# A change to a kernel

A Trainium2 kernel in raw Bass. Each change is traced through the code before it is run; then its result is given, and at the end why.

## The inputs

From the reference program:

~~~python
D_MODEL = 1024
BATCH = 1
SEQ = 256
DEPTH = 1
CHUNK = 64
N_MEM = 256
EPS = 1e-6
NEG_INF = -1e30
N_NORMS = 6
BRANCH_DIM = D_MODEL // 2
N_BRANCH = 3
HEAD_DIM = 64
A_Q_HEADS = BRANCH_DIM // HEAD_DIM
A_KV_HEADS = 2
A_GROUP = A_Q_HEADS // A_KV_HEADS
A_Q_DIM = A_Q_HEADS * HEAD_DIM
A_KV_DIM = A_KV_HEADS * HEAD_DIM
WINDOW = 128
WINDOW_CHUNKS = WINDOW // CHUNK
ATT_BLOCK = 128
SGU_CHUNK = 128
SGU_GROUPS = 4
SGU_DIM = BRANCH_DIM
SGU_GROUP_DIM = SGU_DIM // SGU_GROUPS
POOL_WINDOWS = (2, 4, 8, 16)
POOL_GROUPS = 4
POOL_DIM = BRANCH_DIM
POOL_GROUP_DIM = POOL_DIM // POOL_GROUPS
IN_SIZES = (A_Q_DIM, A_KV_DIM, A_KV_DIM, SGU_DIM, SGU_DIM, POOL_DIM, N_BRANCH * D_MODEL)
IN_DIM = A_Q_DIM + 2 * A_KV_DIM + 2 * SGU_DIM + POOL_DIM + N_BRANCH * D_MODEL
MEM_HEADS = 4
MEM_HEAD_DIM = 128
MEM_DIM = MEM_HEADS * MEM_HEAD_DIM
D_FF = 4 * D_MODEL
DEPTH_2 = 2
N_A = DEPTH_2 // 2
N_B = DEPTH_2 - N_A
N_HEADS = D_MODEL // HEAD_DIM
N_META = 16
BLOCK = 128
CONV_WIDTH = 3
def setup_inputs(seed=0):
    out = dict(first_inputs(seed))
    for name, value in second_inputs(seed + 1).items():
        if name != "x":
            out[name + "_2"] = value
    return out
def setup_inputs(seed=0):
    import zlib
    import numpy as np
    out = dict(_drawn_inputs(seed))
    spreads = {}
    factors = {'attn_sinks': 8.0,
     'norm_mix_g_2': 5.196,
     'norm_ffn_g_2': 4.959,
     'ffn_conv_b_2': 8.0,
     'rw_w1_2': 8.0,
     'rw_w2_2': 8.0,
     'rw_a0_2': 4.356,
     'rw_a1_2': 4.645,
     'rw_a2_2': 4.725,
     'rw_lnx_g_2': 64.0,
     'rw_lnx_b_2': 64.0,
     'kv_norm_g_2': 26.658,
     'final_norm_g_2': 8.082}
    for name, (base, spread) in spreads.items():
        noise = np.random.default_rng([zlib.crc32(name.encode()), seed]).standard_normal(out[name].shape)
        drawn = base * np.exp(spread * noise) if base else spread * noise
        out[name] = __import__('jax').numpy.asarray(drawn.astype(out[name].dtype))
    for name, factor in factors.items():
        out[name] = (out[name] * factor).astype(out[name].dtype)
    return out
~~~

## The kernel

This version passes the check below. Parts that the changes do not touch are left out, as marked.

~~~python
from contextlib import ExitStack
import numpy as np
import concourse.bass as bass
from concourse import mybir
ALU = mybir.AluOpType
ACT = mybir.ActivationFunctionType
F32 = mybir.dt.float32
AX_X = mybir.AxisListType.X
P = 128
D = 1024
KT = D // P
S = 256
META = 16
L = S + META
# ... lines 15 to 19 left out
GB = 4
# ... lines 21 to 48 left out
def shape_constants():
# ... lines 50 to 76 left out
    at, n = {}, 0
    for k, v in parts.items():
        at[k] = (n, n + v.shape[1])
# ... lines 80 to 82 left out
class Chain:
    def __init__(self, eng, sem):
        self.eng, self.sem, self.n, self.loop = eng, sem, 0, None
    def __call__(self, ins):
        ins.then_inc(self.sem, 1)
        self.n += 1
        self.eng.wait_ge(self.sem, self.n if self.loop is None else self.loop * self.per + self.n)
    def enter(self, index, per):
        self.loop, self.per, self.base = index, per, self.n
    def leave(self, times):
        assert self.n - self.base == self.per, (self.n - self.base, self.per)
        self.loop, self.n = None, self.base + self.per * times
class Marks:
    def __init__(self, sem, names):
        self.sem, self.names, self.next = sem, names.split(), 0
    def reach(self, ins, name):
        assert self.names[self.next % len(self.names)] == name, (self.names[self.next], name)
        self.next += 1
        ins.then_inc(self.sem, 1)
    def wait(self, eng, name, it=None):
        n = self.names.index(name) + 1
        eng.wait_ge(self.sem, n if it is None else it * len(self.names) + n)
class Space:
    def __init__(self, tensor, width):
        self.t, self.width, self.at = tensor, width, 0
    def take(self, *dims):
        n = int(np.prod(dims))
        a = self.t[:, self.at:self.at + n]
        self.at += n
        assert self.at <= self.width, (self.at, self.width)
        if len(dims) == 2:
            return a.rearrange("p (a b) -> p a b", a=dims[0])
        if len(dims) == 4:
            return a.rearrange("p (a b c d) -> p a b c d", a=dims[0], b=dims[1], c=dims[2])
        if len(dims) == 3:
            return a.rearrange("p (a b c) -> p a b c", a=dims[0], b=dims[1])
        return a
def program(nc, stream, x_t, mem_t, meta_t, cols_d, consts_d, sinks_d, ws_t, b_sp, w_pool,
            w1_d, a1_d, g1_d, w2_d, a2_d, g2_d, out_t):
    with ExitStack() as ctx:
        def sem(name):
            return ctx.enter_context(nc.semaphore(name))
# ... lines 125 to 128 left out
        small = ctx.enter_context(nc.sbuf_tensor("small", [P, 64], F32))
# ... lines 130 to 132 left out
        arena = ctx.enter_context(nc.sbuf_tensor("arena", [P, width], F32))
        ps = ctx.enter_context(nc.psum_tensor("ps", [P, 8, 512], F32))
        def const(name, rows=P):
            a, b = CONST_AT[name]
            return consts[0:rows, a:b]
# ... lines 138 to 142 left out
        def over(a, n):
            return a.unsqueeze(1).to_broadcast([P, n, a.shape[1]])
        ident = const("ident")
        xr = res[:, :, META:L]
        one = Space(arena, width)
        eps_c = small[:, 0:1]
        gn_eps_c = small[:, 1:2]
        one_c = small[:, 2:3]
        sink_sb = small[:, 8:16]
        h = one.take(KT, S)
        qkv = one.take(N_QKV, S)
        su, sv = one.take(4, S), one.take(4, S)
        pcp = one.take(4, L)
        gates = one.take(24, S)
        sc1, sc0 = one.take(8, 2 * P), one.take(8, P)
        pt1, pt0 = one.take(2, 8, P), one.take(8, P)
        act_up = arena[:, one.at - 24 * S - 16 * P - 8 * P - 16 * P - 8 * P:one.at][:, 0:FF * S].rearrange(
# ... lines 160 to 168 stand in the diff
        memk, memv = one.take(4, S), one.take(2, 512)
        qm = one.take(4, S)
        om = su
        wst, wpl = one.take(4, P), one.take(4, P)
        bsp = one.take(512)
        tmp = one.take(4, S)
        msc = sc1
        mpt = pt1
        print("arena one", one.at, width)
# ... lines 178 to 182 left out
        ev = {}
# ... lines 184 to 191 left out
        mm_s, mm_m, mm_p, mm_n, mm_t, mm_tc, mm_o, mm_y = [sem("mem_" + s) for s in (
            "scores", "max", "exp", "norm", "turned", "turned_copied", "out", "done")]
        yg_done, res_up = sem("y_scaled"), sem("res_updated")
# ... lines 195 to 200 left out
        def arrived(eng, b, it=None):
            v = 16 * (b // RING + 1)
            eng.wait_ge(landed[b % RING], v if it is None else it * 16 + v)
        two = Space(arena, width)
        r_y, k2, vv, lw, bb, gg, kkn = [two.take(KT, L) for _ in range(7)]
# ... lines 206 to 218 stand in the diff
        def sq_blocks(buf, n):
            w = TW[n]
            return buf[0:w, 512 * n:512 * n + 4 * w].rearrange("p (a b) -> p a b", a=4)
        ar = two.take(2, 2, L)
        yy_at = two.at
        bt, kt_ = two.take(2, L), two.take(2, L)
        yy = arena[:, yy_at:yy_at + AW]
        exps = two.at
        cum, ep, en, epre = two.take(2, L), two.take(2, L), two.take(2, L), two.take(2, L)
        dg = arena[:, exps:exps + 2048].rearrange("p (c e j) -> p c e j", c=8, e=4)
        eh = two.take(2, S)
        wu_at = two.at
        bh, kh, vst = two.take(2, S), two.take(2, S), two.take(2, L)
        wu = arena[:, wu_at:wu_at + 12 * P].rearrange("p (n e j) -> p n e j", n=3, e=4)
        lev_at = two.at
        levs = [two.take(AW) for _ in LEVELS[1:]]
        pbuf = arena[:, lev_at:lev_at + 2048].rearrange("p (c e j) -> p c e j", c=8, e=4)
        gbuf = arena[:, lev_at + 2048:lev_at + 4096].rearrange("p (c e j) -> p c e j", c=8, e=4)
        s_at = two.at
        ab, tm, _ = two.take(AW), two.take(AW), two.take(9 * 256 - 2 * AW)
        states = arena[:, s_at:s_at + 9 * 256].rearrange("p (c e j) -> p c e j", c=9, e=4)
        tmt, rb, ak, rk = two.take(AW), two.take(AW), two.take(AW), two.take(AW)
        qq = ak
        vtk, bhk, khk = two.take(3, 2, P), two.take(2, 2, P), two.take(2, 2, P)
        rhs_ = two.take(3, 4, P)
        ecs = two.take(4, 8)
        print("two loop", two.at, width)
# ... lines 246 to 248 left out
        cu = three.take(4, L)
        act2 = three.take(F2, L)
        hq = three.take(KT, L)
# ... lines 252 to 261 stand in the diff
                     "sb_k", "sb_v", "sb_q", "sb_o", "ffb_up", "ffb_down"):
            ev[name] = sem("ev_" + name)
        ld_l = sem("ld_lora")
        mixed = sem("mixed")
        lora_mm, head_mm, lnx, y_root = sem("lora_mm"), sem("head_mm"), sem("lnx"), sem("y_root")
        pe2 = Marks(sem("time_mix_pe"), "w1 a1 g1 kk_sum rk_sum y_sum yv_sum")
        act2m = Marks(sem("time_mix_act"), "tw ta tg tg1 kk_root")
        dve2 = Marks(sem("time_mix_dve"), "kk_sq rk kk_floor kk_inv kkn mu yc_sq var y_inv")
        def tiles_of(m):
            return range(3) if 2 * m <= META else range(2)
        def top(n):
            return LEVELS[-1] if n < 2 else META // 2
        def per_level(*kinds):
            return " " + " ".join(f"{k}{m}_{n}" for m in LEVELS[1:] for k in kinds for n in tiles_of(m)) + " "
        rp = Marks(sem("chunk_pe"), "turned ends a0 a1 a2" + per_level("y", "u") +
                   "akv_0 akv_1 akv_2 wu_0 wu_1 wu_2 pg_0 pg_1 "
                   "s2 q_0 s3 q_1 s4 q_2 s5 s6 s7 s8 yo_0 yo_1 yo_2")
        ra = Marks(sem("chunk_act"), "exps vturned turned ab0 ab1 ab2" + per_level("y") +
                   "wu_0 wu_1 wu_2 g_0 g_1 q_0 q_1 q_2")
        rd = Marks(sem("chunk_dve"), "cum ar bk hats turned ends a0 t0_0 a1 t0_1 a2 t0_2" + per_level("t") +
# ... lines 282 to 292 stand in the diff
            return ps[:, n, 0:w]
        def second_sync(sp):
            sp.wait_ge(normed, 9)
            sp.dma_start(out_t, hf[:, :, META:L]).then_inc(stored, 16)
            sp.wait_ge(stored, 16)
        def second_tensor(pe, mm, tiles, total):
            pe.wait_ge(sqd, 9)
            total(6, xm[0], KT, L, "r1")
            pe.wait_ge(ld_l, 16 * 7)
# ... lines 302 to 307 left out
            lora_in(xm[0], w1s, 0, 64, 4, "w1", 1)
            lora_in(xm[1], a1s, 0, 64, 5, "a1", 2)
            pe.wait_ge(rooted, 9)
            lora_in(xm[2], g1s, 0, P, 6, None, 3)
            lora_in(xm[2], g1s, P, 160, 7, "g1", 3)
# ... lines 313 to 317 left out
            tiles("rw_r", FIRST["rw_r"], 8, xm[0], L)
            def lora_out(w, src, j0, w_b=None, src_b=None):
                for n in range(KT):
# ... lines 321 to 323 left out
                    last = mm(o, w[0:src.shape[0], n * P:(n + 1) * P], src, True, w_b is None)
# ... lines 325 to 327 left out
            act2m.wait(pe, "tg1")
# ... lines 329 to 356 left out
            with pe.Fori(0, 4) as it:
# ... lines 358 to 381 left out
            tiles("sb_v", FIRST["sb_v"], 8, hf, L)
            pe.wait_ge(ev["sb_v"], GB + 8)
            pe.wait_ge(normed, 7)
# ... lines 385 to 393 stand in the diff
            pe.wait_ge(sqd, 13)
            total(6, sqb, KT, L, "fin")
        def ffn_tensor(pe, mm, tiles, total, name, n_sq, n_normed):
# ... lines 397 to 414 left out
        def chunk_tensor(pe, mm, it):
            tr = nc.tensor.transpose
            def head(e):
                p, q = e // 2, e % 2
                return p, q, slice(64 * p, 64 * p + 64)
            rd.wait(pe, "ar", it)
            for n in range(2):
                for q in range(2):
                    tr(ps[:, 0, (2 * n + q) * P:(2 * n + q + 1) * P], ar[:, 0, q, n * P:(n + 1) * P], ident)
# ... lines 424 to 440 left out
            for n in range(3):
# ... lines 442 to 448 left out
                if n == 2:
                    take_wait(pe)
# ... lines 451 to 461 left out
            for li, m in enumerate(LEVELS[1:]):
                for n in tiles_of(m):
                    w = TW[n]
                    rd.wait(pe, "t0_2" if li == 0 and n == 0 else f"{prev}_{n}", it)
                    rl.wait(pe, f"x{m}_{n}", it)
                    if n == 2:
                        take_wait(pe)
# ... lines 469 to 472 left out
                for n in tiles_of(m):
                    w = TW[n]
                    ra.wait(pe, f"y{m}_{n}", it)
                    o2 = 64 if n == 2 else 0
                    if n == 2:
                        take_wait(pe)
# ... lines 479 to 485 left out
            for n in range(3):
                w = TW[n]
                rd.wait(pe, f"t{top(n)}_{n}", it)
                if n == 2:
                    take_wait(pe)
# ... lines 491 to 494 left out
            for n in range(3):
                w = TW[n]
                rd.wait(pe, f"akv_{n}", it)
                if n == 2:
                    take_wait(pe)
# ... lines 500 to 516 left out
            def state(c):
                rd.wait(pe, f"s{c - 1}", it)
                take_wait(pe)
# ... lines 520 to 522 left out
            def queries(n):
# ... lines 524 to 526 left out
                for e in range(4):
# ... lines 528 to 530 left out
                    last = mm(o, const("ident")[:, r], ar[:, 1, q, n * P:n * P + w], False, True)
# ... lines 532 to 548 left out
                        a1 = min(a0 + CH, w)
                        last = mm(ps[r, 5 + n, q * w + a0:q * w + a1], states[0:64, c, e, :],
                                  qb(n)[0:64, e, a0:a1], False, c == chunks[-1])
                rp.reach(last, f"yo_{n}")
# ... lines 553 to 599 stand in the diff
            act2m.reach(f(tw[0:64, :], ps[0:64, 4, 0:L], ACT.Tanh), "tw")
            pe2.wait(act, "a1")
            act2m.reach(cp(ta[0:64, :], ps[0:64, 5, 0:L]), "ta")
            pe2.wait(act, "g1")
            act2m.reach(f(tg0, ps[:, 6, 0:L], ACT.Sigmoid), "tg")
            act2m.reach(f(tg1[0:32, :], ps[0:32, 7, 0:L], ACT.Sigmoid), "tg1")
            for j in range(24):
                act.wait_ge(lora_mm, j + 1)
                n, src = j % 8, gps(4 + j % GB)
                if j < 8:
                    ins = f(lw[:, n, :], src, ACT.Sigmoid, bias=col("w0", n))
                elif j < 16:
                    ins = f(bb[:, n, :], src, ACT.Sigmoid, bias=col("a0", n))
                else:
                    ins = cp(gg[:, n, :], src)
# ... lines 615 to 617 left out
            with act.Fori(0, 4) as it:
# ... lines 619 to 621 left out
            for n in range(KT):
                act.wait_ge(ev["exp_kk"], GB + 16 + n + 1)
                ins = f(kkn[:, n, :], kkn[:, n, :], ACT.Identity, scale=col("lnx_g", n), bias=col("lnx_b", n))
                ins.then_inc(lnx, 1)
            act.wait_ge(ev["rw_o"], GB + 8)
            f(sqb, res[:], ACT.Square).then_inc(sqd, 1)
            ffn_scalar(act, f, root, "ffa", 0, 10)
# ... lines 629 to 637 stand in the diff
            act.wait_ge(ev["ffb_down"], GB + 8)
            f(sqb, res[:], ACT.Square).then_inc(sqd, 1)
            root(6, L, which=13)
        def ffn_scalar(act, f, root, name, layer, which):
# ... lines 642 to 646 left out
            def pair(m, it=None):
                for s in (2 * m, 2 * m + 1):
                    add = (lambda v: v) if it is None else (lambda v: it * 8 + v)
                    addp = (lambda v: v) if it is None else (lambda v: it * 4 + v)
                    act.wait_ge(used, add(b + s + 1))
                    act.wait_ge(ffm, addp(m0 + m + 1))
                    if it is None:
                        sc, bi = cols[:, wc + s:wc + s + 1], cols[:, bc + s:bc + s + 1]
                    else:
                        sc, bi = cols[:, bass.ds(it * 8 + (wc + s), 1)], cols[:, bass.ds(it * 8 + (bc + s), 1)]
                    f(cu[:, s % 4, :], gps(s % GB), ACT.Identity, scale=sc, bias=bi).then_inc(ffc, 1)
                act.wait_ge(ev[name + "_up"], add(GB + 2 * m + 1))
                f(cu[:, (2 * m) % 4, :], cu[:, (2 * m) % 4, :], ACT.Silu).then_inc(ffs, 1)
            with act.Fori(0, 5) as it:
# ... lines 661 to 664 left out
        def chunk_scalar(act, it):
            f, cp = nc.scalar.activation, nc.scalar.copy
            rd.wait(act, "cum", it)
            f(ep, cum, ACT.Exp)
            f(en, cum, ACT.Exp, scale=-1.0)
# ... lines 670 to 672 left out
            src = ps[:, 0, :].rearrange("p (n q r j) -> p n q r j", n=2, q=2, r=2)
            for n in range(2):
                for r in range(2):
                    cp(rhs_[:, n, 2 * r:2 * r + 2, 0:64], src[:, n, :, r, :])
# ... lines 677 to 687 left out
            for m in LEVELS[1:]:
                for n in tiles_of(m):
                    w = TW[n]
                    rp.wait(act, f"y{m}_{n}", it)
                    ra.reach(cp(sq_blocks(yy, n), ps[0:w, ybank[n], 0:4 * w].rearrange(
                        "p (a b) -> p a b", a=4)), f"y{m}_{n}")
# ... lines 694 to 699 left out
                rd.wait(act, f"p_{n}", it)
                ra.reach(cp(gbuf[0:64, 4 * n:4 * n + 4], ps[0:64, 4 * n:4 * n + 4, 256:512].rearrange(
                    "p c (e j) -> p c e j", e=4)), f"g_{n}")
            for n in range(3):
# ... lines 704 to 721 stand in the diff
            link(v.memset(hnp[:, :, 0:1], 0.0))
            hn = hnp[:, :, 1:L + 1]
            link(tt(hn, res[:], col_wide("mix_g", 0, KT, L), ALU.mult))
            normed_to(hn, 9, L, 4)
            dve.wait_ge(normed, 4)
            link(tt(xx, hnp[:, :, 0:L], hn, ALU.subtract))
            for j, (which, buf) in enumerate(((1, 0), (4, 1), (5, 2), (0, 0), (2, 1), (3, 2))):
                if j >= 3:
                    pe2.wait(dve, ("w1", "a1", "g1")[j - 3])
                for k in range(KT):
                    last = stt(out=xm[buf][:, k, :], in0=xx[:, k, :], scalar=col("rw_mix", 8 * which + k),
                               in1=hn[:, k, :], op0=ALU.mult, op1=ALU.add)
# ... lines 734 to 739 left out
            dve2.reach(tt(xx, kkn, kkn, ALU.mult), "kk_sq")
            dve.wait_ge(ev["lora"], GB + 16)
            link(stt(out=hnp[:, :, 0:L], in0=bb, scalar=-1.0, in1=col_wide("k_a", 0, KT, L), op0=ALU.add,
                     op1=ALU.mult))
            link(stt(out=k2, in0=hnp[:, :, 0:L], scalar=1.0, in1=k2, op0=ALU.add, op1=ALU.mult))
            link(tt(hnp[:, :, 0:L], r_y, k2, ALU.mult))
            dve2.reach(tt(hnp[:, :, 0:L], hnp[:, :, 0:L], col_wide("r_k", 0, KT, L), ALU.mult), "rk")
            link(ts(lw, lw, -float(np.exp(-0.5)), None, ALU.mult))
            take("rw_v", FIRST["rw_v"], 8, vv, L)
            pe2.wait(dve, "kk_sum")
            dve2.reach(ts(s16a[0:16, :], ps[0:16, 4, 0:L], 1e-24, None, ALU.max), "kk_floor")
            pe2.wait(dve, "rk_sum")
            link(cpv(s16b[0:16, :], ps[0:16, 5, 0:L]))
            act2m.wait(dve, "kk_root")
            dve2.reach(v.reciprocal(s16a[0:16, :], s16a[0:16, :]), "kk_inv")
            def heads_times(dst, src, name, mm0, op=ALU.mult, ext=None):
                for n in range(KT):
# ... lines 757 to 759 left out
                    tt(dst[:, n, :], src[:, n, :], gps(4 + n % GB), op).then_inc(ev[name], 1)
# ... lines 761 to 764 left out
            with dve.Fori(0, 4) as it:
                link.enter(it, CHUNK_LINKS)
                chunk_vector(dve, link, it, v, tt, stt, cpv)
                link.leave(4)
            rd.wait(dve, "yo_2", 3)
            pe2.wait(dve, "y_sum")
            dve2.reach(ts(s16a[0:16, :], ps[0:16, 4, 0:L], 1.0 / 64, None, ALU.mult), "mu")
            heads_times(kkn, r_y, "exp_kk", 8, ALU.subtract)
# ... lines 773 to 775 left out
            dve2.reach(ts(s16a[0:16, :], ps[0:16, 4, 0:L], 1.0 / 64, GN_EPS, ALU.mult, ALU.add), "var")
# ... lines 777 to 782 left out
            link(tt(kkn, kkn, r_y, ALU.add))
            tt(bb, kkn, gg, ALU.mult).then_inc(mixed, 1)
            def add_to_res(name, per):
                for j in range(KT):
                    dve.wait_ge(used, FIRST[name] + per * (j + 1))
                    tt(res[:, j, :], res[:, j, :], gps(j % GB), ALU.add).then_inc(ev[name], 1)
            add_to_res("rw_o", 1)
            ffn_vector(dve, link, tt, stt, normed_to, add_to_res, "ffa", 0, 10)
# ... lines 791 to 794 left out
            tt(hq, hq, over(rs[:, 0:L], KT), ALU.mult).then_inc(normed, 1)
            take("sb_k", FIRST["sb_k"], 8, kT, L)
            take("sb_v", FIRST["sb_v"], 8, vT, L)
# ... lines 798 to 808 stand in the diff
            link(tt(hf, res[:], col_wide("fin_g", 0, KT, L), ALU.mult))
            normed_to(hf, 13, L, 9)
        def ffn_vector(dve, link, tt, stt, normed_to, add_to_res, name, layer, which):
# ... lines 812 to 816 left out
            def pair(m, it=None):
                add = (lambda x: x) if it is None else (lambda x: it * 8 + x)
                addp = (lambda x: x) if it is None else (lambda x: it * 4 + x)
                for s in (2 * m, 2 * m + 1):
                    dve.wait_ge(ffc, add(layer * 2 * F2 + s + 1))
                    for back, tap in ((1, 1), (2, 0)):
                        at = wc + tap * 2 * F2 + s
                        w = cols[:, at:at + 1] if it is None else cols[:, bass.ds(it * 8 + at, 1)]
                        c = cu[:, s % 4, back:L]
                        ins = stt(out=c, in0=ps[:, s % GB, 0:L - back], scalar=w, in1=c, op0=ALU.mult,
                                  op1=ALU.add)
# ... lines 828 to 831 left out
                dve.wait_ge(ev[name + "_up"], add(GB + 2 * m + 2))
                dve.wait_ge(ffs, addp(layer * F2 + m + 1))
                dst = act2[:, m, :] if it is None else act2[:, bass.ds(it * 4 + m, 1), :]
                tt(dst, cu[:, (2 * m) % 4, :], cu[:, (2 * m + 1) % 4, :], ALU.mult).then_inc(ffm, 1)
            with dve.Fori(0, 5) as it:
                link.enter(it, 8)
# ... lines 838 to 845 left out
        def chunk_vector(dve, link, it, v, tt, stt, cpv):
            two_ = bass.ds(it * 2, 2)
# ... lines 848 to 891 left out
            for m in LEVELS[1:]:
                for n in tiles_of(m):
                    w = TW[n]
                    o2 = 64 if n == 2 else 0
                    rp.wait(dve, f"u{m}_{n}", it)
                    if m != top(n):
                        tt(sq_blocks(tm, n), sq_blocks(tm, n),
                           ps[0:w, uabank[n], 0:4 * w].rearrange("p (a b) -> p a b", a=4), ALU.add)
                    rd.reach(tt(sq_blocks(tmt, n), sq_blocks(tmt, n),
                                ps[0:w, ubbank[n], o2:o2 + 4 * w].rearrange("p (a b) -> p a b", a=4),
                                ALU.add), f"t{m}_{n}")
            for n in range(3):
                w = TW[n]
                rp.wait(dve, f"akv_{n}", it)
                rd.reach(cpv(rhs_[0:w, n, :, 64:P], ps[0:w, n, 0:256].rearrange("p (a b) -> p a b", a=4)),
                         f"akv_{n}")
            for n in range(2):
                rp.wait(dve, f"pg_{n}", it)
                rd.reach(tt(pbuf[0:64, 4 * n:4 * n + 4], dg[0:64, 4 * n:4 * n + 4],
                            ps[0:64, 4 * n:4 * n + 4, 0:256].rearrange("p c (e j) -> p c e j", e=4), ALU.add),
                         f"p_{n}")
            ra.wait(dve, "g_0", it)
            rd.reach(cpv(states[0:64, 1], gbuf[0:64, 0]), "s1")
            for c in range(2, 9):
# ... lines 916 to 918 left out
                rd.reach(tt(states[0:64, c], gbuf[0:64, c - 1],
                            ps[0:64, 0, 0:256].rearrange("p (e j) -> p e j", e=4), ALU.add), f"s{c}")
            for n in range(3):
                w = TW[n]
                rp.wait(dve, f"yo_{n}", it)
                take_wait(dve)
                rd.reach(cpv(r_y[:, two_, n * P:n * P + w],
# ... lines 926 to 958 stand in the diff
                rl.reach(g.tensor_copy(vst, vv[:, bass.ds(it * 2, 2), :]), "v")
                for li, m in enumerate(LEVELS[1:]):
                    for n in tiles_of(m):
                        w = TW[n]
                        if li == 0:
                            ra.wait(pool, f"ab{n}", it)
# ... lines 965 to 970 stand in the diff
            sp.dma_start(consts[:], consts_d).then_inc(ld_c, 16)
            sp.dma_start(cols[:], cols_d).then_inc(ld_c, 16)
            sp.dma_start(xr, x_t).then_inc(ld_x, 16)
# ... lines 974 to 976 left out
            with sp.Fori(0, turns) as i:
                for s in range(RING):
                    sp.wait_ge(used, i * RING + (s + 1))
                    sp.dma_start(ring[:, s, :], stream[bass.ds(i * RING + (RING + s), 1)].rearrange(
# ... lines 981 to 986 left out
        def _(pe):
            def mm(out, lhs, rhs, start=True, stop=True):
                return nc.tensor.matmul(out, lhs, rhs, start=start, stop=stop)
            def tiles(name, b0, n, rhs, t, j0=0, ev_sem=None):
                e = ev_sem or ev[name]
                def body(s, it=None):
                    b, j = b0 + s, j0 + s
                    arrived(pe, b, it)
                    pe.wait_ge(e, j + 1 if it is None else it * RING + (j + 1))
# ... lines 996 to 1088 left out
            for u in range(24):
# ... lines 1090 to 1093 left out
                src = (ya, yb, yc)[u % 3]
# ... lines 1095 to 1181 left out
        def _(act):
            link = Chain(act, act_chain)
            f = nc.scalar.activation
            def root(bank, t, scale=1.0, which=0):
                act.wait_ge(summed, which)
                f(rs[:, 0:t], ps[:, bank, 0:t], ACT.Sqrt, bias=eps_c, scale=scale).then_inc(rooted, 1)
            for dst, src in ((sink_sb, sinks_d), (wst, ws_t), (wpl, w_pool), (bsp[0:1, :], b_sp),
                             (res[:, :, 0:META], meta_t)):
                act.dma_start(dst, src).then_inc(ld_s, 16)
# ... lines 1191 to 1200 left out
            for j in range(18):
                act.wait_ge(used, b + j + 1)
                src = ps[:, j % GB, 0:S]
                if j < 6:
                    f(qkv[:, j, :], src, ACT.Copy).then_inc(ev["qkvs"], 1)
                elif j < 14:
                    f((su if j < 10 else sv)[:, (j - 6) % 4, :], src, ACT.Gelu_apprx_tanh).then_inc(ev["qkvs"], 1)
                else:
                    f(pcp[:, j - 14, META:L], src, ACT.Copy).then_inc(ev["qkvs"], 1)
# ... lines 1210 to 1216 left out
            f(small[:, 32:40], small[:, 32:40], ACT.Exp).then_inc(at_p, 1)
# ... lines 1218 to 1221 left out
            f(small[:, 56:64], small[:, 56:64], ACT.Exp).then_inc(at_p, 1)
# ... lines 1223 to 1234 left out
            for g in range(4):
                last = f(yc[:, g, :], ps[:, 2 + g // 2, (g % 2) * S:(g % 2 + 1) * S], ACT.Copy,
                         scale=col("pool_scale", g))
# ... lines 1238 to 1242 left out
            def squares_of_y(name, n, t, g, sc, sqv=None, ybuf=None, n0=0):
# ... lines 1244 to 1251 left out
                for j in range(n):
                    last = f(sq2(ybuf, 1)[:, j, :], sq2(ybuf, 1)[:, j, :], ACT.Copy, scale=col(g[0], g[1] + j))
                last.then_inc(yg_done, 1)
            def sq2(x, d=0):
                return x if x is not None else (y1 if d else sq)
            squares_of_y("out", 8, S, ("g_norm", 8), 4)
            root(6, S, which=4)
            act.wait_ge(res_up, 1)
# ... lines 1260 to 1266 left out
            for e in range(8):
                ins = f(msc[:, e, :], ps[:, 4 + e // 2, (e % 2) * 256:(e % 2) * 256 + 256], ACT.Exp,
                        bias=small[:, 16 + e:17 + e], scale=128 ** -0.5, accum_out=small[:, 24 + e:25 + e])
                ins.then_inc(mm_p, 1)
            act.wait_ge(mm_t, 1)
            for c in range(2):
                nc.scalar.copy(mpt[:, c, 0:4, :], ps[:, 2 * c, :]).then_inc(mm_tc, 1)
# ... lines 1274 to 1279 stand in the diff
            root(7, S, which=7)
            b = FIRST["up"]
            with act.Fori(0, FF // 8) as it:
# ... lines 1283 to 1290 left out
        def _(dve):
            link = Chain(dve, dve_chain)
            v = nc.vector
            tt, stt, ts = v.tensor_tensor, v.scalar_tensor_tensor, v.tensor_scalar
# ... lines 1295 to 1297 left out
            def residual(which, t, x, yv, up=None):
                dve.wait_ge(yg_done, up)
                inverse_root(which, t)
                link(tt(yv, yv, over(rs[:, 0:t], KT), ALU.mult))
                tt(x, x, yv, ALU.add).then_inc(res_up, 1)
                dve.wait_ge(res_up, up)
            def normed_to(dst, which, t, n):
                inverse_root(which, t)
                tt(dst, dst, over(rs[:, 0:t], dst.shape[1]), ALU.mult).then_inc(normed, 1)
# ... lines 1307 to 1313 left out
            v.memset(win_b[:, :, 0:META], 0.0).then_inc(init_done, 1)
# ... lines 1315 to 1319 left out
            tt(memn, memn, over(rs[:, 0:S], KT), ALU.mult).then_inc(normed0, 1)
# ... lines 1321 to 1325 left out
            for r in range(2):
# ... lines 1327 to 1339 left out
                ts(m, m, -1.0, None, ALU.mult).then_inc(at_m, 1)
# ... lines 1341 to 1356 left out
            tt(sv, sv, over(rs[:, 0:S], 4), ALU.mult).then_inc(sg_n, 1)
# ... lines 1358 to 1370 left out
            for u in range(24):
# ... lines 1372 to 1376 left out
                src, g = ps[:, u % GB, 0:S], gates[:, 8 * br + n, :]
                if br == 0:
                    tt(merged[:, n, :], g, src, ALU.mult).then_inc(ev["branch"], 1)
                else:
                    tt(tmp[:, br, :], g, src, ALU.mult).then_inc(ev["branch"], 1)
# ... lines 1382 to 1387 left out
            def take(name, b, n, dst, t, per=1):
                for j in range(n):
                    dve.wait_ge(used, b + per * (j + 1))
                    v.tensor_copy(dst[:, j, :], ps[:, j % GB, 0:t]).then_inc(ev[name], 1)
# ... lines 1392 to 1407 left out
            ts(small[:, 16:24], small[:, 16:24], -(128 ** -0.5), None, ALU.mult).then_inc(mm_m, 1)
# ... lines 1409 to 1432 left out
            with dve.Fori(0, KT // 2) as it:
                for j in range(2):
                    dve.wait_ge(used, it * 8 + (b + 4 * (j + 1)))
                    dve.sem_inc(passed, 1)
                    v.tensor_copy(y1[:, bass.ds(it * 2 + j, 1), :], ps[:, j, 0:S]).then_inc(ev["down"], 1)
# ... lines 1438 to 1440 left out
        def _(pool):
# ... lines 1442 to 1450 left out
            for k in range(4):
                src = (win_a, win_b)[k % 2]
# ... lines 1453 to 1527 left out
~~~

## The check

Each version is built for the chip and then run in the instruction-level simulator with its race detector on. The run must end, and the outputs must be finite and agree with the reference within bounds. A version can fail by a data race, a semaphore race, a deadlock, NaN or inf, wrong values, a read of memory that it has not written, or a refusal by the build. The simulator fills memory that was never written with NaN and refuses most reads of bytes that still belong to an earlier tile.

## Change 1, to the kernel above

~~~diff
--- before.py
+++ after.py
@@ -160,9 +160,11 @@
             "p (a b) -> p a b", a=FF)
         vtok = one.take(2, P)
         svt = one.take(2, 512)
+        lora_at = one.at
         ya, yb, yc = one.take(4, S), one.take(4, S), one.take(4, S)
         merged = one.take(KT, S)
         memn = one.take(KT, S)
+        sq_at = one.at
         sq = one.take(KT, S)
         y1 = arena[:, one.at:one.at + KT * S].rearrange("p (a b) -> p a b", a=KT)
         win_a, win_b = one.take(4, L), one.take(4, L)
@@ -206,13 +208,15 @@
         s16a, s16b = two.take(L), two.take(L)
         loop_at = two.at
         hnp = two.take(KT, L + 1)
-        xx = two.take(KT, L)
-        xm = [two.take(KT, L) for _ in range(3)]
+        tw, ta, tg0, tg1 = two.take(L), two.take(L), two.take(L), two.take(L)
+        two.at = lora_at
         w1s, a1s, g1s = two.take(KT, 64), two.take(KT, 64), two.take(KT, 160)
         w2s, a2s = two.take(D), two.take(D)
         g2s, g2t = two.take(D), two.take(D)
+        assert two.at <= sq_at
+        xx = two.take(KT, L)
+        xm = [two.take(KT, L) for _ in range(3)]
         print("two", two.at, width)
-        tw, ta, tg0, tg1 = two.take(L), two.take(L), two.take(L), two.take(L)
         two.at = loop_at
         TW = [P, P, META]
         AW = 4 * L
@@ -252,10 +256,10 @@
         kT, vT, qT, oT = [three.take(KT, L) for _ in range(4)]
         print("three", three.at, width)
         four = Space(arena, width)
+        ZW = L + (L - P) + META
         kst, vs2, qst = four.take(2, 384), four.take(2, 384), four.take(2, L)
-        ZW = L + (L - P) + META
-        zs, ll, ee = four.take(4, ZW), four.take(4, ZW), four.take(4, ZW)
-        vk2 = four.take(3, 2, P)
+        zs, ll, ee = [[four.take(2, ZW) for _ in range(2)] for _ in range(3)]
+        vk2 = four.take(2, 3, P)
         assert four.at <= KT * L * 2 + 4 * L + F2 * L
         ZC = [0, L, L + L - P]
         for name in ("rw_r", "rw_k", "rw_v", "lora", "exp_kk", "exp_rk", "rw_o", "ffa_up", "ffa_down",
@@ -282,11 +286,10 @@
                    "akv_0 akv_1 akv_2 p_0 p_1 s1 s2 s3 s4 s5 s6 s7 s8 yo_0 yo_1 yo_2")
         rl = Marks(sem("chunk_pool"), "v" + per_level("x"))
         ffc, ffs, ffm = sem("conv_tap"), sem("conv_silu"), sem("conv_product")
-        sp_ = Marks(sem("stick_pe"), "v z sfx o")
-        sa = Marks(sem("stick_act"), "k abs exp ln w")
-        sd = Marks(sem("stick_dve"), "v q vk l arg o")
+        k_staged, k_z, k_vt, k_vk, k_abs, k_exp, k_ln, k_zr, k_l1, k_l, k_sfx, k_arg, k_w, k_o, k_od = [
+            sem("stick_" + x) for x in ("staged z vt vk abs exp ln zr l1 l sfx arg w o od").split()]
         zeroed = sem("pads_zeroed")
-        CHUNK_LINKS, STICK_LINKS = 8, 2
+        CHUNK_LINKS = 8
         def take_wait(eng):
             eng.sem_inc(passed, 1)
         def gps(n, w=L):
@@ -385,9 +388,8 @@
             pe.sem_inc(ev["sb_q"], GB)
             tiles("sb_q", FIRST["sb_q"], 8, hq, L)
             pe.wait_ge(ev["sb_q"], GB + 8)
-            with pe.Fori(0, 4) as it:
-                stick_tensor(pe, mm, it)
-            sd.wait(pe, "o", 3)
+            stick_units(pe, lambda t, it: stick_tensor(pe, mm, t, it))
+            pe.wait_ge(k_od, KT)
             pe.sem_inc(ev["sb_o"], GB)
             tiles("sb_o", FIRST["sb_o"], 8, oT, L)
             ffn_tensor(pe, mm, tiles, total, "ffb", 12, 8)
@@ -553,47 +555,66 @@
         def qb(n):
             w = TW[n]
             return qq[:, 512 * n:512 * n + 4 * w].rearrange("p (a b) -> p a b", a=4)
-        def stick_tensor(pe, mm, it):
-            sd.wait(pe, "v", it)
+        def stick_units(eng, turn):
+            turn(0, None)
+            turn(1, None)
+            with eng.Fori(0, 3) as it:
+                turn(2, it)
+                turn(3, it)
+            turn(8, None)
+            turn(9, None)
+        def unit(eng, s, u, it):
+            if u >= 0:
+                eng.wait_ge(s, u + 1 if it is None else it * 2 + (u + 1))
+        def z_products(pe, mm, u, it):
+            b = u % 2
+            unit(pe, k_staged, u, it)
+            unit(pe, k_vk, u - 1, it)
+            unit(pe, k_zr, u - 2, it)
             for n in range(3):
-                for q in range(2):
-                    last = nc.tensor.transpose(ps[:, 4 + n, q * P:(q + 1) * P], vs2[:, q, n * P:(n + 1) * P],
-                                               ident)
-            sp_.reach(last, "v")
-            sa.wait(pe, "k", it)
-            sd.wait(pe, "q", it)
-            for q in range(2):
+                last = nc.tensor.transpose(ps[:, 7, n * P:(n + 1) * P], vs2[:, b, n * P:(n + 1) * P], ident)
+            last.then_inc(k_vt, 1)
+            for p in range(2):
+                r = slice(64 * p, 64 * p + 64)
+                for i in range(3):
+                    last = mm(ps[:, 2 * b + p, ZC[i]:ZC[i] + L - i * P], kst[r, b, i * P:(i + 1) * P],
+                              qst[r, b, i * P:L])
+            last.then_inc(k_z, 1)
+        def stick_tensor(pe, mm, t, it):
+            if t == 0:
+                z_products(pe, mm, 0, it)
+            if 1 <= t <= 8:
+                u, b = t - 1, (t - 1) % 2
+                unit(pe, k_l, u, it)
+                unit(pe, k_arg, u - 1, it)
+                for e in range(2):
+                    for i in range(3):
+                        last = mm(ps[:, 4 + e, ZC[i]:ZC[i] + L - i * P], const("after"),
+                                  ll[b][:, e, ZC[i]:ZC[i] + L - i * P], True, i == 2)
+                        for j in range(i + 1, 3):
+                            w = L - j * P
+                            last = mm(ps[:, 4 + e, ZC[i] + (j - i) * P:ZC[i] + (j - i) * P + w],
+                                      const("ones"), ll[b][:, e, ZC[j]:ZC[j] + w], False, j == 2)
+                last.then_inc(k_sfx, 1)
+            if t + 1 <= 7 or it is not None and t == 7:
+                z_products(pe, mm, t + 1, it)
+            if 1 <= t <= 8:
+                unit(pe, k_w, u, it)
+                unit(pe, k_vk, u, it)
+                unit(pe, k_od, u - 1, it)
                 for p in range(2):
                     r = slice(64 * p, 64 * p + 64)
                     for i in range(3):
-                        last = mm(ps[:, 2 * q + p, ZC[i]:ZC[i] + L - i * P], kst[r, q, i * P:(i + 1) * P],
-                                  qst[r, q, i * P:L])
-            sp_.reach(last, "z")
-            sd.wait(pe, "l", it)
-            for e in range(4):
-                for i in range(3):
-                    last = mm(ps[:, 4 + e, ZC[i]:ZC[i] + L - i * P], const("after"), ll[:, e, ZC[i]:ZC[i] + L - i * P],
-                              True, i == 2)
-                    for j in range(i + 1, 3):
-                        w = L - j * P
-                        last = mm(ps[:, 4 + e, ZC[i] + (j - i) * P:ZC[i] + (j - i) * P + w], const("ones"),
-                                  ll[:, e, ZC[j]:ZC[j] + w], False, j == 2)
-            sp_.reach(last, "sfx")
-            sa.wait(pe, "w", it)
-            for q in range(2):
-                for p in range(2):
-                    r = slice(64 * p, 64 * p + 64)
-                    for i in range(3):
-                        last = mm(ps[r, q, i * P:L], vk2[:, i, q, r], ee[:, 2 * q + p, ZC[i]:ZC[i] + L - i * P],
+                        last = mm(ps[r, 6, i * P:L], vk2[:, b, i, r], ee[b][:, p, ZC[i]:ZC[i] + L - i * P],
                                   i == 0, i == 2)
-            sp_.reach(last, "o")
+                last.then_inc(k_o, 1)
+        def load_lora(act):
+            for dst, src in ((w1s, w1_d), (a1s, a1_d), (g1s, g1_d), (w2s[0:64, :], w2_d), (a2s[0:64, :], a2_d),
+                             (g2s, g2_d[0:P, :]), (g2t[0:32, :], g2_d[P:160, :])):
+                act.dma_start(dst, src).then_inc(ld_l, 16)
         def second_scalar(act, link, f, root, squares_of_y):
             cp = nc.scalar.copy
-            for dst, src in ((w1s, w1_d), (a1s, a1_d), (g1s, g1_d), (w2s[0:64, :], w2_d), (a2s[0:64, :], a2_d),
-                             (g2s, g2_d[0:P, :]), (g2t[0:32, :], g2_d[P:160, :])):
-                if dst is w1s:
-                    act.wait_ge(res_up, 3)
-                act.dma_start(dst, src).then_inc(ld_l, 16)
+            act.wait_ge(res_up, 3)
             f(xm[0], res[:], ACT.Square).then_inc(sqd, 1)
             root(6, L, which=9)
             pe2.wait(act, "w1")
@@ -629,9 +650,7 @@
             act.wait_ge(ev["ffa_down"], GB + 8)
             f(sqb, res[:], ACT.Square).then_inc(sqd, 1)
             root(6, L, which=11)
-            act.wait_ge(zeroed, 1)
-            with act.Fori(0, 4) as it:
-                stick_scalar(act, f, it)
+            stick_units(act, lambda t, it: stick_scalar(act, f, t, it))
             act.wait_ge(ev["sb_o"], GB + 8)
             f(sqb, res[:], ACT.Square).then_inc(sqd, 1)
             ffn_scalar(act, f, root, "ffb", 1, 12)
@@ -704,18 +723,22 @@
                 w = TW[n]
                 rp.wait(act, f"q_{n}", it)
                 ra.reach(cp(qb(n)[0:64], ps[0:64, 1 + n, 0:4 * w].rearrange("p (a b) -> p a b", a=4)), f"q_{n}")
-        def stick_scalar(act, f, it):
-            with_k = nc.scalar.copy(kst[:, :, 0:L], kT[:, bass.ds(it * 2, 2), :])
-            sa.reach(with_k, "k")
-            sp_.wait(act, "z", it)
-            z = ps[:, 0:4, 0:ZW]
-            sa.reach(f(ee, z, ACT.Abs, scale=0.125), "abs")
-            sa.wait(act, "abs", it)
-            sa.reach(f(ee, ee, ACT.Exp, scale=-1.0), "exp")
-            sa.wait(act, "exp", it)
-            sa.reach(f(ee, ee, ACT.Ln, bias=one_c), "ln")
-            sd.wait(act, "arg", it)
-            sa.reach(f(ee, zs, ACT.Exp), "w")
+        def stick_scalar(act, f, t, it):
+            if t <= 7:
+                u, b = t, t % 2
+                unit(act, k_vt, u, it)
+                unit(act, k_o, u - 2, it)
+                nc.scalar.copy(vk2[:, b], ps[:, 7, 0:3 * P].rearrange("p (a b) -> p a b", a=3)).then_inc(k_vk, 1)
+                unit(act, k_z, u, it)
+                f(ee[b], ps[:, 2 * b:2 * b + 2, 0:ZW], ACT.Abs, scale=0.125).then_inc(k_abs, 1)
+                unit(act, k_abs, u, it)
+                f(ee[b], ee[b], ACT.Exp, scale=-1.0).then_inc(k_exp, 1)
+                unit(act, k_exp, u, it)
+                f(ee[b], ee[b], ACT.Ln, bias=one_c).then_inc(k_ln, 1)
+            if 1 <= t <= 8:
+                u, b = t - 1, (t - 1) % 2
+                unit(act, k_arg, u, it)
+                f(ee[b], zs[b], ACT.Exp).then_inc(k_w, 1)
         def second_vector(dve, link, v, tt, stt, ts, inverse_root, residual, normed_to, take):
             cpv = v.tensor_copy
             dve.wait_ge(sqd, 9)
@@ -798,11 +821,7 @@
             take("sb_q", FIRST["sb_q"], 8, qT, L)
             v.memset(kst[:, :, L:384], 0.0)
             v.memset(vs2[:, :, L:384], 0.0).then_inc(zeroed, 1)
-            with dve.Fori(0, 4) as it:
-                link.enter(it, STICK_LINKS)
-                stick_vector(dve, link, it, v, tt, stt, ts, cpv)
-                link.leave(4)
-            sd.wait(dve, "o", 3)
+            stick_units(dve, lambda t, it: stick_vector(dve, t, it, v, tt, stt, ts, cpv))
             add_to_res("sb_o", 1)
             ffn_vector(dve, link, tt, stt, normed_to, add_to_res, "ffb", 1, 12)
             dve.wait_ge(ev["ffb_down"], GB + 8)
@@ -926,33 +945,41 @@
                              ps[:, 5 + n, 0:2 * w].rearrange("p (q t) -> p q t", q=2)), f"yo_{n}")
         def ecs_wide():
             return ecs[0:64].rearrange("p e c -> p c e").unsqueeze(3).to_broadcast([64, 8, 4, 64])
-        def stick_vector(dve, link, it, v, tt, stt, ts, cpv):
-            two_ = bass.ds(it * 2, 2)
-            take_wait(dve)
-            sd.reach(cpv(vs2[:, :, 0:L], vT[:, two_, :]), "v")
-            sd.reach(cpv(qst, qT[:, two_, :]), "q")
-            sp_.wait(dve, "v", it)
-            sd.reach(cpv(vk2.rearrange("p n q j -> p n (q j)"), ps[:, 4:7, 0:256]), "vk")
-            sa.wait(dve, "abs", it)
-            z = ps[:, 0:4, 0:ZW]
+        def stick_vector(dve, t, it, v, tt, stt, ts, cpv):
             diag = [(ZC[i], min(P, L - i * P)) for i in range(3)]
             rest = [(P, L), (L + P, L + P + META)]
-            for a, w in diag:
-                stt(out=zs[:, :, a:a + w], in0=z[:, :, a:a + w], scalar=0.125,
-                    in1=over(const("strict_neg")[:, 0:w], 4), op0=ALU.mult, op1=ALU.add)
-            for a, b in rest:
-                ts(zs[:, :, a:b], z[:, :, a:b], 0.125, None, ALU.mult)
-            link(ts(ll, z, 0.125, 0.0, ALU.mult, ALU.max))
-            sa.wait(dve, "ln", it)
-            link(stt(out=ll, in0=ll, scalar=-1.0, in1=ee, op0=ALU.mult, op1=ALU.subtract))
-            for a, w in diag:
-                last = tt(ll[:, :, a:a + w], ll[:, :, a:a + w], over(const("strict")[:, 0:w], 4), ALU.mult)
-            sd.reach(last, "l")
-            sp_.wait(dve, "sfx", it)
-            sd.reach(tt(zs, zs, ps[:, 4:8, 0:ZW], ALU.add), "arg")
-            sp_.wait(dve, "o", it)
-            take_wait(dve)
-            sd.reach(cpv(oT[:, two_, :], ps[:, 0:2, 0:L]), "o")
+            if t <= 7:
+                b = t % 2
+                unit(dve, k_abs, t, it)
+                unit(dve, k_w, t - 2, it)
+                z = ps[:, 2 * b:2 * b + 2, 0:ZW]
+                for a, w in diag:
+                    stt(out=zs[b][:, :, a:a + w], in0=z[:, :, a:a + w], scalar=0.125,
+                        in1=over(const("strict_neg")[:, 0:w], 2), op0=ALU.mult, op1=ALU.add)
+                for a, e in rest:
+                    ts(zs[b][:, :, a:e], z[:, :, a:e], 0.125, None, ALU.mult)
+                ts(ll[b], z, 0.125, 0.0, ALU.mult, ALU.max).then_inc(k_zr, 1)
+            if 1 <= t <= 8:
+                unit(dve, k_sfx, t - 1, it)
+                c = (t - 1) % 2
+                tt(zs[c], zs[c], ps[:, 4:6, 0:ZW], ALU.add).then_inc(k_arg, 1)
+            if t <= 7:
+                unit(dve, k_ln, t, it)
+                unit(dve, k_zr, t, it)
+                stt(out=ll[b], in0=ll[b], scalar=-1.0, in1=ee[b], op0=ALU.mult,
+                    op1=ALU.subtract).then_inc(k_l1, 1)
+                unit(dve, k_l1, t, it)
+                for a, w in diag:
+                    last = tt(ll[b][:, :, a:a + w], ll[b][:, :, a:a + w], over(const("strict")[:, 0:w], 2),
+                              ALU.mult)
+                last.then_inc(k_l, 1)
+            if t >= 2:
+                u = t - 2
+                unit(dve, k_o, u, it)
+                dst = oT[:, u, :] if it is None else oT[:, bass.ds(it * 2 + u, 1), :]
+                if it is not None:
+                    take_wait(dve)
+                cpv(dst, ps[:, 6, 0:L]).then_inc(k_od, 1)
         def second_gpsimd(pool, link, g):
             with pool.Fori(0, 4) as it:
                 rd.wait(pool, "cum", it)
@@ -965,6 +992,22 @@
                         rl.reach(g.tensor_tensor(sq_blocks(levs[li], n), sq_blocks(ab, n),
                                                  const(f"level{m}", w)[:, 0:w].unsqueeze(1).to_broadcast(
                                                      [w, 4, w]), ALU.mult), f"x{m}_{n}")
+            pool.wait_ge(zeroed, 1)
+            pool.wait_ge(ev["sb_q"], GB + KT)
+            for u in range(2):
+                stage_unit(pool, g, u, None)
+            with pool.Fori(0, 3) as it:
+                for u in (2, 3):
+                    stage_unit(pool, g, u, it)
+        def stage_unit(pool, g, u, it):
+            b = u % 2
+            unit(pool, k_z, u - 2, it)
+            at = slice(u, u + 1) if it is None else bass.ds(it * 2 + u, 1)
+            if it is not None:
+                take_wait(pool)
+            g.tensor_copy(kst[:, b:b + 1, 0:L], kT[:, at, :])
+            g.tensor_copy(vs2[:, b:b + 1, 0:L], vT[:, at, :])
+            g.tensor_copy(qst[:, b:b + 1, :], qT[:, at, :]).then_inc(k_staged, 1)
         block = ctx.enter_context(nc.Block())
         @block.sync
         def _(sp):
@@ -1274,6 +1317,7 @@
             act.wait_ge(mm_o, 1)
             nc.scalar.copy(om[:, :, 0:P], ps[:, 4, :].rearrange("p (a b) -> p a b", a=4)).then_inc(mm_y, 1)
             squares_of_y("mem_o", 8, S, ("g_norm", 24), 6)
+            load_lora(act)
             root(6, S, which=6)
             act.wait_ge(res_up, 2)
             f(sq, xr, ACT.Square).then_inc(sqd, 1)
~~~

### Trace

1. The hunks in order.
   - Layout of `one`: `lora_at` and `sq_at` are recorded.
   - Layout of `two`: `tw..tg1` move behind `hnp`, the LoRA weights move to `lora_at`, and `xx` and `xm` follow them.
   - Layout of `four`: `zs`, `ll` and `ee` become two two-head buffers each, and `vk2` becomes `(2,3,P)`.
   - Semaphores: the three stick Marks become fifteen plain semaphores, and `STICK_LINKS` goes.
   - PE: `stick_units` drives `z_products` (banks 0-3 and 7), the suffix sums (banks 4, 5) and the output (bank 6), and ends on `k_od`.
   - ACT: `load_lora` moves before `root(6, S, which=6)`, and `stick_scalar` works by unit.
   - DVE: `stick_vector` works by unit.
   - Pool: `stage_unit` fills `kst`, `vs2` and `qst`.

2. Does the new layout overlap itself? In words, `one` before `lora_at` is h 2048, qkv 1536 (six slots are evacuated into it), su and sv 2048, pcp 1088, gates 6144, sc1 2048, sc0 1024, pt1 2048, pt0 1024, vtok 256 and svt 1024. The total is 20288. `sq_at` adds 3072+2048+2048, giving 27456. In `two`, the seven KT×L buffers take 15232 and the s16 pair 544. `hnp` then ends at 17960 and `tg1` at 19048, below 20288. The weights take 512+512+1280+4·1024 = 6400 and end at 26688, so `assert two.at <= sq_at` holds. `xx` and `xm` end at 35392. `one` itself reaches 37312 with `tmp` and passed its width assertion, so these fit.

3. Does the early LoRA DMA overwrite live data? Its targets are `ya/yb/yc`, `merged` and part of `memn`. `load_lora` follows `squares_of_y("mem_o", ...)`, which consumes the PE output of the memory projection. The PE reads of the branch results, `merged` and `memn` belong to earlier products, and matmuls complete in program order according to the Trainium skill. Some waits inside `squares_of_y` are left out. No printed later line reads those buffers under their old names. The reader's `pe.wait_ge(ld_l, 16 * 7)` matches seven DMAs of 16.

4. `xm[0]` now lies on the end of `sq` and on `y1`. Its first write is the Square after `act.wait_ge(res_up, 3)`. `residual` raises `res_up` on the add that follows the `yv` scaling, so the `y1` reads are over. That closes it.

5. Layout of `four`: kst 768, vs2 768, qst 544, three pairs of 2·2·432 = 5184, vk2 768. The total of 8032 equals the former layout. Fifteen names are unpacked from fifteen words.

6. Are the pads and the staged data ready? Pool waits `zeroed` and then `ev["sb_q"] >= GB + KT` = 12, which is GB from PE plus eight DVE copies. The `kT` and `vT` copies precede those on the DVE. PE reads the staged tiles only after `k_staged`. Pool touches SBUF only.

7. WAR on the double buffers.
   - `kst/vs2/qst[b]`: Pool waits `k_z` of u-2.
   - Banks 2b and 2b+1: PE waits `k_zr` of u-2, and the DVE issues that after `k_abs`, so both readers are done.
   - Bank 7: PE waits `k_vk` of u-1.
   - Banks 4 and 5: `k_arg` of u-1. Bank 6: `k_od` of u-1.
   - `vk2[b]` and `ee[b]`: ACT waits `k_o` of u-2. `zs[b]`: DVE waits `k_w` of u-2.
   - `ll[b]` is rewritten at turn t after turn t-1 waited for `k_sfx` of t-2.
   
   Same-engine reads of `ll` have `k_zr` and `k_l1` waits, and ACT's chain has `k_abs` and `k_exp`. No gap appears.

8. First trips. PE at t=0 runs z(0) and, since `t + 1 <= 7`, z(1). z(1) needs `k_staged` ≥ 2 and `k_vk` ≥ 1, and ACT's turn 0 gives the latter from `k_vt` ≥ 1. At t=1 PE runs sfx(0) after `k_l` ≥ 1, then z(2) and o(0). z(2) waits `k_staged` ≥ 3, `k_vk` ≥ 2 and `k_zr` ≥ 1. Pool stages unit 2 after `k_z` ≥ 1. Nothing is circular here.

9. Middle trip, `it` = 1: t=2 is turn 4 and calls `z_products(pe, mm, 3, it)`, unit 5, which waits `k_staged` ≥ 2+4 = 6. t=3 is turn 5 and calls unit 6, which waits for 7. Pool's trip 1 stages units 4 and 5 and its trip 2 stages units 6 and 7, so values 6 and 7 do arrive.

10. Last loop trip, `it` = 2: t=2 is turn 6 and calls unit 7, with `k_staged` ≥ 4+4 = 8. t=3 is turn 7. Is the ninth unit suppressed? The guard is `if t + 1 <= 7 or it is not None and t == 7`. In the loop `t` is the literal 3, not 3+2·it, so `4 <= 7` is true on every trip. The code is emitted once in the loop body and runs on trip 2 as well. It calls `z_products(pe, mm, 4, it)`, whose first wait is `eng.wait_ge(s, it * 2 + (u + 1))` = 4+5 = 9.

11. Can `k_staged` reach 9? Its only increment is at the end of `stage_unit`. That runs for u=0 and 1, then for u=2 and 3 over `pool.Fori(0, 3)`: 2+6 = 8. Trip indices start at 0 and end one below the bound, as `rd.wait(dve, "yo_2", 3)` after `Fori(0, 4)` shows. So 8 is the maximum, and PE waits for ever at turn 7, before o(6).

12. The consequence on the other engines: `k_o` has reached 6 (o(0) to o(5)). DVE's turn 8 waits `unit(dve, k_o, 6, None)` = 7 and stops. PE never reaches `pe.wait_ge(k_od, KT)`, ACT stops on `ev["sb_o"]`, and `second_sync` stops on `normed` ≥ 9. No engine can add a staged unit.

13. The remaining unit counts agree: the DVE copies out units 0-1, 2-3 and 4-5 in the loop and 6 and 7 in turns 8 and 9. ACT and DVE use `t <= 7` only for their own unit t, which in the loop tops out at unit 7 as intended. Only the PE look-ahead overshoots.

14. Weighing: the left-out lines around the LoRA load leave a small chance of an earlier race, but the printed ordering supports that move. The ninth `z_products` is certain on every schedule, because a wait for 9 faces a semaphore that ends at 8. The forecast is a hang in the stick-breaking loop, on its last trip.

Verdict before the run: it deadlocks (chance of passing: 2 in 100).

### Result

The version deadlocked.

~~~text
DeadlockException: Deadlock detected!
simulate(): machine quiescent with 21 timeline(s) still parked — deadlock:
  core 0 I-3240: parked on SemWait { wait: SyncWait { sync_type: semaphore, id: 194, ant_name: Some("stick_staged"), wait_mode: sem_ge_reg, wait_value: None, wait_reg: Some("PE_tmp_3236") }, receive_overhead_ns: 12 }
  core 0 I-4650: parked on SemWait { wait: SyncWait { sync_type: semaphore, id: 205, ant_name: Some("stick_arg"), wait_mode: sem_ge_imm, wait_value: Some(8), wait_reg: None }, receive_overhead_ns: 8 }
  core 0 I-6229: parked on SemWait { wait: SyncWait { sync_type: semaphore, id: 204, ant_name: Some("stick_sfx"), wait_mode: sem_ge_imm, wait_value: Some(8), wait_reg: None }, receive_overhead_ns: 7 }
[cut]
~~~

## Trying a fix

Steps 10 and 11 found it: PE's register wait on `stick_staged` is the ninth-unit wait against 8. ACT's `stick_arg` 8 and the DVE's `stick_sfx` 8 need sfx(7), which PE never issues. Turns 6 and 7 must carry literal numbers so that the look-ahead guard works.

~~~diff
--- before.py
+++ after.py
@@ -559,7 +559,9 @@
             turn(0, None)
             turn(1, None)
-            with eng.Fori(0, 3) as it:
+            with eng.Fori(0, 2) as it:
                 turn(2, it)
                 turn(3, it)
+            turn(6, None)
+            turn(7, None)
             turn(8, None)
             turn(9, None)
~~~

The loop now covers turns 2 to 5; turn 6 looks ahead to unit 7 and turn 7 to none, so PE waits for at most 8 staged units. Buffer parities, wait values and increments are unchanged on PE, ACT and DVE, and Pool keeps its three trips. The `k_od` total stays 8. The risk is a race or wrong value after this point, which the hang hid; the recounted waits make that unlikely. Chance of passing: 86 in 100.

The patched version passed the check.

The run confirms that the hang is gone and that the check finds no race or wrong value behind it; the patched version was not run on a chip. The patch cures the fault and keeps the change's overlap, for two more turns of unrolled code. "increments are unchanged" is false for the DVE: `take_wait(dve)` raises `passed` four times there, not six. On PE the ninth unit's waits, the one for 9 among them, and the increments of `k_vt` and `k_z` written behind them are gone, so "unchanged" holds there only for units 0 to 7. A bound on the look-ahead in PE's last trip alone would also do.

## Why change 1 failed

A `Fori` body is emitted once, so a Python guard in it sees the literal `t` and gives every trip the same answer. The message fits this: PE's wait on `stick_staged` takes its value from a register, as a wait in the loop body does. Before the change `stick_tensor` worked only on its own trip's heads, with no look-ahead that could outrun its producer. A chip would hang too (not run): the Trainium skill's page on debugging hangs names unsatisfiable semaphore waits as a cause.

The trace in hindsight. The forecast was right, and by the real cause. Steps 10 and 11 decided it.

Step 12 is false at least twice. "DVE's turn 8 waits `unit(dve, k_o, 6, None)` = 7 and stops": DVE stops earlier in that turn, on `k_sfx` ≥ 8. "ACT stops on `ev["sb_o"]`": ACT stops in its turn 8 on `k_arg` ≥ 8. Both follow from the code and match the message. Its claim that `second_sync` stops on `normed` ≥ 9 is not borne out by what is printed: Sync also has the ring loop, which waits on `used`, and the lines that place `second_sync` and set `RING` are left out.

Step 3 rested partly on left-out lines. The patched version keeps the early `load_lora`, the new layout and the bank waits, so the check finds no fault in them.

To carry over. When unrolled turns become a `Fori` body traced once, evaluate each Python guard with the literal index and run the last trip's look-ahead. Compare its wait value with the producer's total number of increments.
